# A change to a kernel

A Trainium2 kernel in Tile. Each change is traced through the code before it is run; then its result is given, and at the end why.

## The inputs

From the reference program:

~~~python
D_MODEL = 1024
BATCH = 1
SEQ = 512
DEPTH = 1
CHUNK = 64
HEAD_DIM = 64
D_RWKV = 512
D_ATT = 512
D_MIX = D_RWKV + D_ATT
N_RWKV_HEADS = D_RWKV // HEAD_DIM
N_ATT_HEADS = D_ATT // HEAD_DIM
LORA_W = 64
LORA_A = 64
N_LEFT_CHUNKS = 8
BAND = (N_LEFT_CHUNKS + 1) * CHUNK
REL_CLIP = 128
N_REL = CHUNK + REL_CLIP
RMS_EPS = 1e-6
GN_EPS = 64e-5
D_SHIFT = 4 * D_RWKV + LORA_W + LORA_A
D_IN = D_SHIFT + 4 * D_ATT
D_MIX_2 = D_MODEL
SSD_WIDTH = D_MIX_2 // 2
SSD_HEAD_DIM = 64
SSD_HEADS = SSD_WIDTH // SSD_HEAD_DIM
SSD_GROUPS = 2
SSD_STATE = 128
SSD_CONV = 4
SSD_CHUNK = 128
ATTN_WIDTH = D_MIX_2 // 4
ATTN_HEAD_DIM = 64
ATTN_HEADS = ATTN_WIDTH // ATTN_HEAD_DIM
ATTN_BLOCK = 128
CONV_WIDTH = D_MIX_2 - SSD_WIDTH - ATTN_WIDTH
CONV_KERNEL = 31
XBC_WIDTH = SSD_WIDTH + 2 * SSD_GROUPS * SSD_STATE
D_IN_2 = SSD_WIDTH + XBC_WIDTH + SSD_HEADS + 3 * ATTN_WIDTH + ATTN_HEADS + 2 * CONV_WIDTH
N_EXPERT_GROUPS = 4
EXPERTS_PER_GROUP = 8
TOP_K = 2
D_EXPERT = 512
def setup_inputs(seed=0):
    out = dict(first_inputs(seed))
    for name, value in second_inputs(seed + 1).items():
        if name != "x":
            out[name + "_2"] = value
    return out
def setup_inputs(seed=0):
    import zlib
    import numpy as np
    out = dict(_drawn_inputs(seed))
    spreads = {}
    factors = {'b_ada': 3.905,
     'w2': 4.417,
     'k_k': 8.0,
     'k_a': 5.31,
     'lnx_g': 4.336,
     'lnx_b': 8.0,
     'q_norm_g': 8.0,
     'k_norm_g': 8.0,
     'rel_bias': 5.151,
     'norm_mix_g_2': 6.496,
     'ssd_conv_b_2': 7.637,
     'ssd_d_2': 200.0,
     'ssd_norm_g_2': 7.919,
     'fox_f_bias_2': 3.531,
     'fox_norm_g_2': 8.0,
     'cm_conv_b_2': 8.0,
     'cm_ln_g_2': 8.0,
     'cm_ln_b_2': 8.0,
     'norm_ffn_g_2': 5.35,
     'b_router_group_2': 8.0,
     'b_router_expert_2': 8.0,
     'final_norm_g_2': 22.637}
    for name, (base, spread) in spreads.items():
        noise = np.random.default_rng([zlib.crc32(name.encode()), seed]).standard_normal(out[name].shape)
        drawn = base * np.exp(spread * noise) if base else spread * noise
        out[name] = jnp.asarray(drawn.astype(out[name].dtype))
    for name, factor in factors.items():
        out[name] = (out[name] * factor).astype(out[name].dtype)
    return out
~~~

## The kernel

This version passes the check below. Parts that the changes do not touch are left out, as marked.

~~~python
from contextlib import ExitStack, contextmanager
from heapq import heappop, heappush
import numpy as np
import concourse.bacc as bacc
import concourse.bass as bass
import concourse.tile as tile
from concourse import mybir
from concourse.bass_utils import run_bass_kernel_spmd
F32 = mybir.dt.float32
F32R = mybir.dt.float32r
I32 = mybir.dt.int32
AF = mybir.ActivationFunctionType
ALU = mybir.AluOpType
AX = mybir.AxisListType
PSUM = bass.MemoryType.PSUM
NT = 4
NEG = -3.0e38
KD = 8
# ... lines 19 to 61 left out
def pack_inputs(i):
# ... lines 63 to 94 left out
    tiles = lambda w: np.ascontiguousarray(w.reshape(8, 128, -1, 128).transpose(2, 1, 0, 3))
# ... lines 96 to 101 left out
    a["wout2"] = tiles(i["w_out_2"][0])
# ... lines 103 to 120 left out
    for q, (_, v) in enumerate(CONSTS):
        a[f"const{q}"] = v
    a["iota"] = np.ascontiguousarray(np.broadcast_to(np.arange(1024, dtype=np.float32), (128, 1024)))
    wrt = np.concatenate([i["w_router_group_2"][0], i["w_router_expert_2"][0]], axis=1)
    a["wr"] = np.ascontiguousarray(wrt.reshape(8, 128, 36).transpose(1, 0, 2).reshape(128, 288))
    wx = np.empty((32, 12, 128, 1024), np.float32)
    for u, n in enumerate(("w_gate_2", "w_up_2")):
# ... lines 128 to 133 left out
class View:
# ... lines 135 to 142 left out
    def rearrange(self, *a, **k):
        return View(self.ap.rearrange(*a, **k), self.inst)
    def unsqueeze(self, *a):
        return View(self.ap.unsqueeze(*a), self.inst)
    def to_broadcast(self, *a):
        return View(self.ap.to_broadcast(*a), self.inst)
# ... lines 149 to 163 left out
        self.rec, self.name = rec, name
    def __getattr__(self, op):
        return lambda *a, **k: self.rec.add(self.name, op, a, k)
class Recorder:
    ACT_SETS = ({"Exp", "Tanh", "Square", "Copy", "Identity"}, {"Ln", "Exp", "Square", "Copy", "Identity"})
    def __init__(self, tc, areas, banks, where=None):
        self.tc, self.nc = tc, tc.nc
# ... lines 171 to 176 stand in the diff
        self.tensor, self.vector, self.scalar, self.gpsimd, self.sync = (
            Engine(self, n) for n in ("tensor", "vector", "scalar", "gpsimd", "sync"))
    def tile(self, shape, dtype, name="", space="sb", area=None):
        n = 1
        for s in shape[1:]:
            n *= s
        inst = len(self.insts)
        at = self.where[inst] if self.where else 0
        if space == "ps":
            ap = self.banks[at][:shape[0], :n]
            self.insts.append(("ps", n, name, at))
        else:
            area = area or ("r" if dtype == F32R else "i" if dtype == I32 else "f")
            ap = self.areas[area][:shape[0], at:at + n]
            self.insts.append((area, n, name, at))
        if len(shape) == 3:
            ap = ap.rearrange("p (a b) -> p a b", b=shape[2])
        elif len(shape) == 4:
            ap = ap.rearrange("p (a b c) -> p a b c", b=shape[2], c=shape[3])
        return View(ap, inst)
    def load(self, eng, view, top, after=None):
        reg = ("reg", len(self.ops))
        self.add(eng, "values_load", (), {"in_": view, "top": top, "reg": reg, "after": after})
        return reg
    def scatter(self, dram, idx, src, top):
        self.add("gpsimd", "dma_scatter", (dram,), {"in_": src, "idx": idx, "top": top})
    def gather(self, dst, dram, idx):
        self.add("gpsimd", "dma_gather", (dst,), {"in_": dram, "idx": idx})
    def dram(self, ap, name):
        self.insts.append(("d", 0, name, 0))
        return View(ap, len(self.insts) - 1)
    def dram_out(self, ap):
        return self.dram(ap, "out")
    def keep(self, shared):
        self.tail = []
        def walk(v):
            if isinstance(v, View):
                self.tail.append(v)
            elif isinstance(v, dict):
# ... lines 216 to 221 left out
    def adopt(self, shared):
# ... lines 223 to 226 left out
        if isinstance(shared, dict):
# ... lines 228 to 231 left out
    def add(self, eng, op, a, k):
        reads, writes = [], []
        for i, v in enumerate(a):
# ... lines 235 to 241 left out
        if self.joined is not None:
            self.joined.append(len(self.ops))
        if self.ranked:
            self.ranks[len(self.ops)] = len(self.ranks)
        self.ops.append((eng, op, a, k, reads, writes))
    @contextmanager
    def together(self):
        self.joined = []
        yield
        for i in self.joined:
            self.groups[i] = self.joined
        self.joined = None
# ... lines 254 to 258 left out
    def flex(self, *forms):
        eng, op, a, k = forms[0]
        self.add(eng, op, a, k)
        if len(forms) > 1:
            self.forms[len(self.ops) - 1] = [(e, o, aa, kk) + self.ops[-1][4:] for e, o, aa, kk in forms]
    def copy(self, out, in_, scale=None):
        on = ("scalar", "vector")
        f = {"scalar": ("activation", (out, in_, AF.Copy), {} if scale is None else {"scale": scale}),
             "vector": ("tensor_copy", (out, in_), {}) if scale is None else ("tensor_scalar", (out, in_, scale, None, ALU.mult), {}),
             "gpsimd": ("tensor_copy", (out, in_), {}) if scale is None else ("tensor_scalar", (out, in_, scale, None, ALU.mult), {})}
        self.flex(*[(e,) + f[e] for e in on])
    def tt(self, out, a, b, op):
        self.vector.tensor_tensor(out, a, b, op)
    def arrange(self, times=None, far=0, areas=None, fresh=True):
        count = len(self.insts)
        if times is None:
            a, b, far, close = range(len(self.ops)), range(len(self.ops)), FAR, CLOSE
        else:
            (a, b), close = times, min(far, CLOSE_T)
        born, dies, begin, end = [None] * count, [-1] * count, [0.0] * count, [0.0] * count
        for i, o in enumerate(self.ops):
            for v in o[4] + o[5]:
                k = v.inst
                if born[k] is None:
                    born[k], begin[k] = i, a[i]
                dies[k], end[k] = i, max(end[k], b[i])
# ... lines 285 to 291 stand in the diff
            todo = [k for k in range(count) if self.insts[k][0] == area and born[k] is not None and k not in self.adopted]
            long = lambda k: dies[k] - born[k] > LONG
            home_of = [(home[3], home[3] + home[1], born[k], dies[k], begin[k], end[k]) for k, home in self.adopted.items() if home[0] == area]
            first = {}
            def rank(k):
                n = self.insts[k][1]
                c, v = (0, -n) if long(k) else (1, -n) if n >= BIG else (2, born[k])
# ... lines 299 to 301 left out
            def spot(k, q):
                n, f, l, tf, tl = self.insts[k][1], born[k], dies[k], begin[k], end[k]
# ... lines 304 to 316 left out
            def fit():
                m = len(home_of)
                for k in sorted(todo, key=rank):
# ... lines 320 to 324 left out
            if fresh:
                for _ in range(TRIES):
# ... lines 327 to 333 left out
            for q, k in enumerate(todo):
                n = self.insts[k][1]
                box[m + q] = where[k], where[k] + n, born[k], dies[k], begin[k], end[k]
            for _ in range(AGAIN):
                for q, k in enumerate(todo):
# ... lines 339 to 342 left out
    def cost(self, o, warm=True):
# ... lines 344 to 349 left out
        if eng == "tensor":
            passes, m, n, _ = self.mm(o)
# ... lines 352 to 383 left out
    def mm(o):
        if o[1] == "transpose":
            v = o[4][0].ap
            return 1, v.shape[0], 2 * v.shape[0], v.shape[0]
        l, r = o[3]["lhsT"].ap, o[3]["rhs"].ap
        m = n = 1
        for s in l.shape[1:]:
            m *= s
        for s in r.shape[1:]:
            n *= s
        if "float32r" in str(r.dtype):
            return 1, m, n, l.shape[0]
        return 2, m, 2 * n, l.shape[0]
    def shape(self, o):
        _, m, _, rows = self.mm(o)
        size = lambda v: 32 if v <= 32 else 64 if v <= 64 else 128
        return size(rows), size(m)
    def pieces(self, v):
# ... lines 402 to 407 left out
        row = (self.banks[0] if a == "ps" else self.areas[a]).shape[1]
# ... lines 409 to 421 left out
    def depend(self):
        ops, grp = self.ops, self.groups
# ... lines 424 to 440 left out
        for j, o in enumerate(ops):
            preds = {}
            if o[0] == "tensor":
                key = o[5][0].inst
# ... lines 445 to 448 left out
            wr = [x for v in o[5] for x in self.pieces(v)]
# ... lines 450 to 498 left out
        for _ in range(n):
# ... lines 500 to 514 left out
    def schedule(self, need=None):
        ops, grp = self.ops, self.groups
# ... lines 517 to 551 left out
        for k, (a, m, _, _) in enumerate(self.insts):
            if a == "ps" and (first[k] is not None or k in self.adopted):
                lo = 0 if k in self.adopted else first[k]
                hi = n if k in self.adopted or span[k] >= 1 << 30 else first[k] + span[k]
# ... lines 556 to 580 left out
        def seek(k, now):
# ... lines 582 to 586 left out
            key = (a, m, how)
# ... lines 588 to 655 left out
        order = []
# ... lines 657 to 676 left out
        while len(order) < n:
# ... lines 678 to 699 left out
            if e == "scalar" and aset is not None:
                keep = [i for i in cand if self.op(i, e)[1] != "activation" or self.func(self.op(i, e)) in aset]
# ... lines 702 to 705 left out
            if e == "tensor" and shape is not None:
                keep = [i for i in cand if self.shape(ops[i]) == shape]
# ... lines 708 to 721 left out
            for i in grp.get(i, (i,)):
# ... lines 723 to 744 left out
                end = free[e] = t + c
                self.start[i] = t
                if self.kind(i) == "dma":
                    dma_free = max(dma_free, t + 1700) + self.dbytes(i) / RATE
                    end = dma_free
# ... lines 750 to 768 left out
        self.order = order
# ... lines 770 to 772 left out
        self.ops = [self.ops[i] for i in perm]
# ... lines 774 to 776 left out
        self.at = {j: new[i] for j, i in self.at.items()}
        self.ranks = {new[i]: r for i, r in self.ranks.items()}
    def keys(self, lead):
        key = list(self.start)
# ... lines 781 to 784 left out
    def best(self, rounds):
        kept, need = None, None
        for r in range(rounds + 1):
            places = self.schedule(need)
# ... lines 789 to 792 left out
        self.makespan, places, self.order, self.start, self.fin, self.chosen = kept
        return places
    def follow(self, other):
        self.order, self.makespan, self.start, self.fin = other.order, other.makespan, other.start, other.fin
# ... lines 797 to 840 left out
TAIL2 = 3
BIAS = {"vector": 1.6}
PRE, MOREW = 14, "g" * 8 + "f" * 8
AHEAD = 1.5
AHEAD_FROM = 30
LASTN = 1
# ... lines 847 to 850 left out
Y2_ORDER = (6, 7, 0, 1, 2, 3, 4, 5)
# ... lines 852 to 854 left out
ITER = 4
# ... lines 856 to 858 left out
NEXP = 32
WIN = 96
# ... lines 861 to 873 left out
def trace(R, T, off, dbg=None, stop=None):
    def mmps(name="mm", tag="mm", bufs=2, shape=(128, 512)):
        return R.tile(list(shape), F32, name, "ps")
    C = {}
# ... lines 878 to 900 left out
    nhalf = R.tile([128, 8], F32, "nhalf")
    R.gpsimd.memset(nhalf, -0.5)
    th = R.tile([128, 16], F32, "th")
    R.scalar.activation(th, cc, AF.Tanh, scale=0.5)
# ... lines 905 to 914 left out
                R.tensor.matmul(p[32 * j:32 * j + 32], lhsT=C["ident"][0:2, bias[j // 2]:bias[j // 2] + 1].to_broadcast([2, 32]),
                                rhs=rows[:, 512 * (j % 2):512 * (j % 2) + 512], start=True, stop=False, tile_position=(0, 32 * j))
# ... lines 917 to 934 left out
            R.tensor.transpose(p[:, 128 * m:128 * m + 128], r[:, 128 * m:128 * m + 128], C["ident"])
# ... lines 936 to 945 left out
    H = [mat("hhi"), mat("hlo")]
    ALL = slice(0, 512)
    HALF = (slice(0, 256), slice(256, 512))
    def split_h(k, src, G, SH, rx, ts=ALL):
        h = R.tile([128, ts.stop - ts.start], F32, "hf")
        hi, lo = H[0][k][:, ts], H[1][k][:, ts]
        R.vector.scalar_tensor_tensor(h, src[:, ts], G, rx, ALU.mult, ALU.mult)
        R.scalar.activation(hi, h, AF.Identity, bias=SH)
# ... lines 954 to 957 left out
        R.tensor.matmul(p, lhsT=C["ones"], rhs=tot, start=True, stop=True)
# ... lines 959 to 961 left out
        R.scalar.activation(o, o, AF.Exp, scale=-0.5)
        return o
    quads = R.tile([128, 1], F32, "quads")
    R.vector.tensor_reduce(quads, C["ident"].rearrange("p (q r) -> p q r", r=32)[:, :, 0], AX.X, ALU.add)
    tot = None
    for k in range(KD):
# ... lines 968 to 971 left out
        tot = sq
# ... lines 973 to 993 left out
    def wsplit(src, n=1024, raw=None):
        if raw is None:
            raw = load([128, n], src, "wraw")
        hi = R.tile([128, n], F32R, "whi")
        R.copy(hi, raw)
        lo = R.tile([128, n], F32R, "wlo")
        R.tt(lo, raw, hi.bitcast(F32), ALU.subtract)
        return hi, lo
    def proj_k(p, hi, lo, k, ks=range(KD), first=0, ts=ALL):
        a, b = (t[:, 128 * (k - first):128 * (k - first) + 128] for t in (hi, lo))
        R.tensor.matmul(p, lhsT=a, rhs=H[0][k][:, ts], start=(k == ks[0]), stop=False)
        R.tensor.matmul(p, lhsT=a, rhs=H[1][k][:, ts], start=False, stop=False)
        R.tensor.matmul(p, lhsT=b, rhs=H[0][k][:, ts], start=False, stop=(k == ks[-1]))
    def proj_c(src, ks=range(KD)):
        hi, lo = wsplit(src)
# ... lines 1009 to 1045 left out
        R.scalar.activation(o, p, AF.Copy, scale=om[:, j:j + 1])
# ... lines 1047 to 1050 left out
    def head_sums(p, sq):
        hi, lo = R.tile([128, 512], F32R, "sqh"), R.tile([128, 512], F32R, "sql")
        R.copy(hi, sq)
        R.tt(lo, sq, hi.bitcast(F32), ALU.subtract)
        R.tensor.matmul(p, lhsT=bdr, rhs=hi, start=True, stop=False)
        R.tensor.matmul(p, lhsT=bdr, rhs=lo, start=False, stop=True)
# ... lines 1057 to 1080 left out
    HS = (slice(0, 64), slice(64, 128))
# ... lines 1082 to 1092 left out
            R.tensor.transpose(p[:, 128 * q:128 * q + 128], src[:, 2 * q:2 * q + 2].rearrange("p c n -> p (c n)"), C["ident"])
        v = p[:, 0:64 * NC].rearrange("p (q h n) -> p q h n", h=2, n=64)
        return [(h, g, v[HS[g], :, h]) for h in range(2) for g in range(2)]
    def rwkv_unit(lane, pr, half, kx, kk, vx, rx, gx, st_):
# ... lines 1097 to 1099 left out
        ts = slice(W * half, W * half + W)
        kx, kk, vx, rx, gx = (v3(t[:, ts]) for t in (kx, kk, vx, rx, gx))
        mm = R.tensor.matmul
        p = rps("pz")[:, :W]
        mm(p, lhsT=wa2[0:64, cs_], rhs=tw[:, ts], start=True, stop=True)
        sth = t256("sth")
        R.scalar.activation(sth, v3(p), AF.Tanh, scale=0.5, bias=hw0[:, c1])
# ... lines 1107 to 1116 left out
        R.scalar.activation(Ei, cm, AF.Exp, scale=-1.0)
# ... lines 1118 to 1122 left out
        mm(p, lhsT=wa2[64:128, cs_], rhs=wa[64:128, ts], start=True, stop=True)
        ath = t256("ath")
        R.scalar.activation(ath, v3(p), AF.Tanh, scale=0.5, bias=ha0[:, c1])
# ... lines 1126 to 1154 left out
            R.tensor.transpose(pt[:, 128 * c:128 * c + 128], BK[:, c], C["ident"])
# ... lines 1156 to 1194 left out
            R.tensor.transpose(flat(pf), fl(Tm), C["ident"])
# ... lines 1196 to 1244 left out
        Y = view(rps("py"), 64)
        for o, whole, w in ((p, True, slice(128, 192)), (Y, False, slice(64, 128))):
# ... lines 1247 to 1252 left out
        S = st_[0] if st_ else None
# ... lines 1254 to 1257 left out
        S2 = R.tile([128, 64], F32, "S")
# ... lines 1259 to 1288 left out
        mm(p, lhsT=C["bd"], rhs=fl(rk), start=True, stop=True)
# ... lines 1290 to 1292 left out
        R.scalar.activation(gth, gx, AF.Tanh, scale=0.5)
# ... lines 1294 to 1308 left out
        R.scalar.activation(kk, kx, AF.Square, scale=Pc["k_k"][:, c1])
# ... lines 1310 to 1313 left out
        R.scalar.activation(kk, kk, AF.Exp, scale=-0.5)
# ... lines 1315 to 1333 left out
    def qk_norm(j, g, name):
# ... lines 1335 to 1339 left out
        ps = mmps("pss")
# ... lines 1341 to 1343 left out
        R.scalar.activation(sq, sq, AF.Exp, scale=-0.5)
# ... lines 1345 to 1359 left out
    def scores(parts, h, qt, n):
        Q, K, L = parts
        ts = slice(128 * qt, 128 * qt + 128)
        S = mmps("S")[:, :n]
        R.tensor.matmul(S, lhsT=Q[h][:, ts], rhs=K[h][:, :n], start=True, stop=False)
        R.tensor.matmul(S, lhsT=Q[h][:, ts], rhs=L[h][:, :n], start=False, stop=True)
# ... lines 1366 to 1369 left out
        R.vector.tensor_tensor_reduce(P_, S, bias, 1.0, NEG, ALU.add, ALU.max, accum_out=mx)
        R.vector.tensor_scalar(mx, mx, -1.0, None, ALU.mult)
        sm = R.tile([128, 1], F32, "sm")
        R.scalar.activation(P_, P_, AF.Exp, bias=mx, accum_out=sm)
# ... lines 1374 to 1379 left out
            R.tensor.transpose(pt[:, 128 * c:128 * c + 128], src[:, 128 * c:128 * c + 128], C["ident"])
# ... lines 1381 to 1396 left out
        R.scalar.activation(sg, p, AF.Tanh, scale=0.5)
# ... lines 1398 to 1425 left out
        for _ in att_stream():
# ... lines 1427 to 1430 left out
    Yd = R.dram(T["yscr"], "Yd")
# ... lines 1432 to 1435 left out
    A = {}
    def ada_stream():
        r = yield from ada(0, 2048, [0, 1])
        A["g"] = R.tile([128, 16], F32, "G1")
# ... lines 1440 to 1471 left out
    def token_product(lhi, llo, tiles, n, done, ts=(range(NT),)):
        ps = [mmps("tp")[:, :n] for _ in range(NT)]
        parts = [(wsplit(src, nk * n), nk) for src, nk in tiles] if len(ts) > 1 else [(src, nk) for src, nk in tiles]
        for some in ts:
            k = 0
            for w, nk in parts:
                hi, lo = w if len(ts) > 1 else wsplit(w, nk * n)
# ... lines 1479 to 1488 left out
    def spread(r, j, name, n=2):
        o = R.tile([128, 512 * n], F32, name)
        for q in range(n):
            p = mmps("sp")
            R.tensor.matmul(p, lhsT=C["ident"][0:r.shape[0], 32 * (j + q):32 * (j + q) + 1].to_broadcast([r.shape[0], 128]), rhs=r, start=True, stop=True)
            R.copy(o[:, 512 * q:512 * q + 512], p)
        return o
    def out_product(yk, ks, w, gate, x, done, tail):
        H[:] = [mat("yhi"), mat("ylo")]
        for k in ks:
            split(H[0][k], H[1][k], yk[k])
        src = lambda m: w[m].rearrange("p k c -> p (k c)")
        def add(m, p, ts):
            R.vector.scalar_tensor_tensor(x[m][:, ts], p[:, ts], gate[:, m:m + 1], x[m][:, ts], ALU.mult, ALU.add)
            done(m, ts)
        for m in range(KD - tail):
            add(m, proj_c(src(m), ks), ALL)
        last = range(KD - tail, KD)
        parts = {m: (mmps(), *wsplit(src(m))) for m in last}
        for ts in HALF:
            for m in last:
                p, hi, lo = parts[m]
                for k in ks:
                    proj_k(p[:, ts], hi, lo, k, ks, ts=ts)
        for ts in HALF:
            for m in last:
                add(m, parts[m][0], ts)
    vec = load([128, 64], T["vec"], "vec")
    wr = R.tile([128, 8, 36], F32, "wr")
    R.sync.dma_start(wr.rearrange("p k c -> p (k c)"), T["wr"])
    G3, SH3 = A["f"]
    p = mmps("lgb")[:, :36]
    for k in range(KD):
        R.tensor.matmul(p, lhsT=SH3[:, k:k + 1].to_broadcast([128, 128]), rhs=wr[:, k], start=(k == 0), stop=(k == KD - 1))
    lgb = R.tile([128, 36], F32, "lgb")
    R.tt(lgb, p, vec[:, 28:64], ALU.add)
    R.tt(wr, wr, G3.unsqueeze(2).to_broadcast([128, 8, 36]), ALU.mult)
    x1 = []
    for m in range(KD):
        x1.append(R.tile([128, 512], F32, "x1"))
        R.sync.dma_start(x1[m], T["xt"][m])
    tot = [None, None]
    def squares(m, ts):
        sq = R.tile([128, ts.stop - ts.start], F32, "xsq")
        R.scalar.activation(sq, x1[m][:, ts], AF.Square)
        if ts != ALL:
            h = HALF.index(ts)
            R.tt(sq, sq, tot[h], ALU.add)
            tot[h] = sq
        else:
            if m:
                R.tt(sq, sq, whole[0], ALU.add)
            whole[0] = sq
            tot[:] = [sq[:, h] for h in HALF]
    whole = [None]
# ... lines 1544 to 1552 left out
    for ts, part in zip(HALF, tot):
# ... lines 1554 to 1560 left out
    y2 = [y2s[:, k] for k in range(4)] + [y2f[:, k] for k in range(2)] + y2c
# ... lines 1562 to 1572 left out
    sp = R.tile([128, NT, 12], F32, "sp")
    R.vector.scalar_tensor_tensor(sp, arg, -1.0, arg, ALU.mult, ALU.min)
    R.scalar.activation(sp, sp, AF.Exp)
    R.scalar.activation(sp, sp, AF.Ln, bias=1.0)
# ... lines 1577 to 1599 left out
        R.scalar.activation(u, p, AF.Identity, scale=cw4[:, j, 3:4], bias=cb4[:, j:j + 1])
# ... lines 1601 to 1611 left out
        R.scalar.activation(zs, p, AF.Tanh, scale=0.5)
# ... lines 1613 to 1633 left out
                R.tensor.transpose(pt[:, 128 * j:128 * j + 128], xc[j][:, ts], C["ident"])
# ... lines 1635 to 1641 left out
                R.tensor.transpose(pt[:, 128 * g:128 * g + 128], Bc[g][:, ts], C["ident"])
# ... lines 1643 to 1696 left out
            pt = mmps("yt")
            for j in range(4):
                R.tensor.transpose(pt[:, 128 * j:128 * j + 128], yc[:, 128 * j:128 * j + 128], C["ident"])
# ... lines 1700 to 1718 left out
        R.tensor.transpose(pt, cum, C["ident"])
# ... lines 1720 to 1726 left out
                R.tensor.matmul(p[:, 128 * t:128 * t + 128], lhsT=C["ident"][0:16, r:r + 1].to_broadcast([16, 128]), rhs=cT, start=True, stop=True)
# ... lines 1728 to 1755 left out
            pt = mmps("yt")[:, 0:256]
            for j in range(2):
                R.tensor.transpose(pt[:, 128 * j:128 * j + 128], o[:, 128 * j:128 * j + 128], C["ident"])
# ... lines 1759 to 1761 left out
    def cnv_stream():
# ... lines 1763 to 1788 left out
        for j in range(2):
            R.tensor.matmul(p, lhsT=C["ones"], rhs=vs[j], start=(j == 0), stop=(j == 1))
# ... lines 1791 to 1798 left out
        for j in range(2):
            R.tensor.matmul(p, lhsT=C["ones"], rhs=sq[j], start=(j == 0), stop=(j == 1))
# ... lines 1801 to 1803 left out
        R.scalar.activation(rv, rv, AF.Exp, scale=-0.5)
        for j in range(2):
# ... lines 1806 to 1809 left out
            R.tt(y2[6 + j], sq[j], vs[j], ALU.mult)
        yield
    three = [ssd_stream(), fox_stream(), cnv_stream()]
    run([(three[i], w, 1) for i, w in B_ORDER])
    if stop == "y2":
        for k in range(KD):
            dbg("y2", (k, slice(None)), y2[k])
        return
    loaded = []
# ... lines 1819 to 1850 stand in the diff
        for t in range(NT):
            p = mmps("tr")
            for k in range(4):
                R.tensor.transpose(p[:, 128 * k:128 * k + 128], x1[4 * h + k][:, 128 * t:128 * t + 128], C["ident"])
            R.copy(xs_[t][:, 512 * h:512 * h + 512], p)
    for t in range(NT):
# ... lines 1857 to 1882 stand in the diff
        m = t_([NT], name + "m")
        R.vector.tensor_reduce(m, v, AX.X, ALU.max)
        e = t_([NT, n], name + "e")
        R.tt(e, v, m.unsqueeze(2).to_broadcast([128, NT, n]), ALU.is_equal)
        R.tt(e, e, C["desc"][:, 8 - n:].unsqueeze(1).to_broadcast([128, NT, n]), ALU.mult)
        mm = t_([NT], name + "mm")
        R.vector.tensor_reduce(mm, e, AX.X, ALU.max)
        o = t_([NT, n], name + "o")
        R.tt(o, e, mm.unsqueeze(2).to_broadcast([128, NT, n]), ALU.is_equal)
        return m, o
    lgg = lg[:, :, 0:4]
    gm, og = first_max(lgg, 4, "g")
    ge = t_([NT, 4], "ge")
    R.tt(ge, lgg, gm.unsqueeze(2).to_broadcast([128, NT, 4]), ALU.subtract)
# ... lines 1897 to 1902 left out
    og4 = og.unsqueeze(3).to_broadcast([128, NT, 4, 8])
    R.tt(v4(e4), v4(lg[:, :, 4:36]), og4, ALU.mult)
# ... lines 1905 to 1910 left out
    wts = t_([2, NT], "wts")
# ... lines 1912 to 1917 left out
    R.tt(wts[:, 0], den, pg, ALU.mult)
    R.tt(wts[:, 1], wts[:, 0], ex, ALU.mult)
    OH = []
    for o in (o1, o2):
        oh = t_([NT, 32], "oh")
        R.tt(v4(oh), og4, o.unsqueeze(2).to_broadcast([128, NT, 4, 8]), ALU.mult)
# ... lines 1924 to 1931 left out
    R.tensor.matmul(prk[:, 0:128], lhsT=C["tris"], rhs=As.rearrange("p t e -> p (t e)"), start=True, stop=False)
    R.tensor.matmul(prk[:, 32:128], lhsT=C["ones"], rhs=Ac[:, 0:3].rearrange("p t e -> p (t e)"), start=False, stop=True)
    R.tensor.matmul(prk[:, 128:160], lhsT=C["ones"], rhs=Ac[:, 3], start=True, stop=True)
    cnt = t_([32], "cnt")
    R.vector.tensor_copy(cnt, prk[:, 128:160])
    one32 = t_([32], "one32")
    R.gpsimd.memset(one32, 1.0)
    st0 = t_([32], "st0")
    R.vector.tensor_tensor_scan(st0, one32, cnt, 0.0, ALU.mult, ALU.add)
    R.tt(st0, st0, cnt, ALU.subtract)
    posm = t_([NT, 32], "posm")
    R.tt(posm, prk[:, 0:128].rearrange("p (t e) -> p t e", t=4), st0.unsqueeze(1).to_broadcast([128, NT, 32]), ALU.add)
    pos = t_([2, NT], "pos")
    for j in range(2):
        R.tt(OH[j], OH[j], posm, ALU.mult)
        R.vector.tensor_reduce(pos[:, j], OH[j], AX.X, ALU.add)
    posi = t_([2 * NT], "posi", I32)
    R.vector.tensor_copy(posi, pos.rearrange("p j t -> p (j t)"))
    rel = []
    for e in range(NEXP - LASTN, NEXP):
        rel.append(t_([2, NT], "rel"))
        R.vector.tensor_scalar(rel[-1], pos, st0[:, e:e + 1], None, ALU.subtract)
        if e < NEXP - 1:
            far = t_([2, NT], "far")
            R.vector.tensor_scalar(far, rel[-1], cnt[:, e:e + 1], 4096.0, ALU.is_ge, ALU.mult)
            R.tt(rel[-1], rel[-1], far, ALU.add)
    sti = t_([32], "sti", I32)
    R.vector.tensor_copy(sti, st0)
    def slot_table(start, count, n, name, parts):
        o = t_([n], name)
        place = C["slot" if parts == 1 else f"place{parts}"].to_broadcast([128, n])
        R.tt(o, place, count, ALU.is_ge)
        R.vector.scalar_tensor_tensor(o, o, 4096.0, start, ALU.mult, ALU.add)
        R.tt(o, o, place, ALU.add)
        oi = t_([n], name + "i", I32)
        if parts == 1:
            R.vector.tensor_copy(oi, o)
        else:
# ... lines 1970 to 1976 stand in the diff
        R.vector.scalar_tensor_tensor(xw, cnt, c + 0.5, xw, ALU.is_ge, ALU.add)
    xin = t_([32], "xin")
    R.vector.tensor_tensor_scan(xin, one32, xw, 0.0, ALU.mult, ALU.add)
    xex = t_([32], "xex")
    R.tt(xex, xin, xw, ALU.subtract)
    wide = lambda v: v.unsqueeze(1).to_broadcast([128, MORE, 32])
    ix = C["iota"][:, 0:MORE]
    iw = ix.unsqueeze(2).to_broadcast([128, MORE, 32])
# ... lines 1985 to 1994 left out
    R.vector.tensor_scalar(off1, xex, -float(WIN), float(WIN), ALU.mult, ALU.add)
    iwin = t_([MORE], "iwin")
    R.vector.tensor_scalar(iwin, ix, float(WIN), None, ALU.mult)
    tmp = t_([32], "xtmp")
    R.tt(tmp, st0, off1, ALU.add)
# ... lines 2000 to 2002 left out
    R.tt(tmp, cnt, off1, ALU.subtract)
# ... lines 2004 to 2006 left out
    R.vector.tensor_copy(xei[:, 0:MORE], pick(C["iota"][:, 0:32], "xe"))
# ... lines 2008 to 2010 left out
    slx = [slot_table(xst, xct, MORE, "slx", n) for n in (2, 4)]
    io = R.tile([128, 1024], F32, "io")
    R.sync.dma_start(io, T["iota"])
    hs = R.tile([128, KD, 1024 + WIN], F32, "hs", area="g")
    R.gpsimd.memset(hs[:, :, 1024:], 0.0)
    tid = R.tile([128, NT, 2], F32, "tid")
    for t in range(NT):
        R.vector.tensor_scalar(tid[:, t], C["slot"].to_broadcast([128, 2]), 128.0 * t, None, ALU.add)
# ... lines 2019 to 2033 stand in the diff
            xr = R.tile([128, 1024], F32, "xr")
            R.gather(xr, Xd, tok[:, g:g + 1])
            for h in range(2):
                p = mmps("hs")
                for k in range(4):
                    R.tensor.transpose(p[:, 128 * k:128 * k + 128], xr[:, 512 * h + 128 * k:512 * h + 128 * k + 128], C["ident"])
                for k in range(4 * h, 4 * h + 4):
                    o, i = hs[:, k, lo + 128 * g:lo + 128 * g + 128], p[:, 128 * k - 512 * h:128 * k - 512 * h + 128]
                    gk, sk = G3[:, k:k + 1], SH3[:, k:k + 1]
                    R.flex(("scalar", "activation", (o, i, AF.Identity), {"scale": gk, "bias": sk}),
                           ("vector", "tensor_scalar", (o, i, gk, sk, ALU.mult, ALU.add), {}))
    g2, g4 = R.tile([128, 512], F32, "gf2"), R.tile([128, 256], F32, "gf4")
    for q in range(2):
        p = mmps("sp")
        R.tensor.matmul(p, lhsT=C["ident"][0:64, 32 * q:32 * q + 1].to_broadcast([64, 128]), rhs=S["gf"], start=True, stop=True)
        R.copy(g2[HS[q]], p[HS[q]])
        for n in range(2):
# ... lines 2051 to 2077 stand in the diff
        next(work[e])
        if h and e not in lasts:
            for _ in work[e]:
                pass
    total, rows = [], []
    for t in range(NT):
# ... lines 2084 to 2103 stand in the diff
            R.tt(a[:, c], a[:, c], p, ALU.add)
        last_norm(R, T, t, a, b, fg, nhalf)
    return dict(C=C, hs=hs, xei=xei, slx=slx, Yd=Yd, xs=xs_, posi=posi, wts=wts, g2=g2, g4=g4, fg=fg, nhalf=nhalf)
class Rings:
    def __init__(self, R, loaded, more):
        self.R, self.ring, self.at = R, list(loaded) + [None] * len(more), len(loaded)
        self.area = [None] * len(loaded) + list(more)
    def load(self, src):
        i = self.at % len(self.ring)
        self.at += 1
        if self.ring[i] is None:
            self.ring[i] = self.R.tile([128, 1024], F32, "xraw", area=self.area[i])
        self.R.sync.dma_start(self.ring[i], src)
        return self.ring[i]
def expert_code(R, C, hs, Yd, rings, g2, g4):
    bank = lambda name: R.tile([128, 512], F32, name, "ps")
    window = lambda ap, v: ap[:, :, bass.ds(v, WIN)]
    up, gate = slice(0, 64), slice(64, 128)
# ... lines 2122 to 2129 stand in the diff
            R.scalar.activation(hw, rows, AF.Copy)
        else:
            R.scalar.activation(hw, rows.dyn(R.load("scalar", start, top, after=last[0]), window), AF.Copy)
            last[0] = len(R.ops) - 1
        p, p4 = bank("pg"), bank("pg4")[:, 0:256]
        for q in range(0, 8, 2):
            g, u = piece(q), piece(q + 1)
            for kk in range(2):
                k, c = q + kk, 512 * kk
                with R.together():
                    for o, w in ((up, u), (gate, g)):
                        mm(p[o], lhsT=hw[:, k, 0:64], rhs=w[:, c:c + 512], start=(k == 0), stop=(k == KD - 1), tile_position=(0, o.start))
            for kk in range(2):
                k = q + kk
                with R.together():
                    for n, o in enumerate(quarters):
                        c = 512 * kk + 256 * (n % 2)
                        mm(p4[o], lhsT=hw[:, k, 64:96], rhs=(u, g)[n // 2][:, c:c + 256], start=(k == 0), stop=(k == KD - 1), tile_position=(0, o.start))
        pt = bank("pt")[:, 0:384]
        for src, n, at in ((p, 512, 0), (p4, 256, 256)):
            hid = R.tile([128, n], F32, "hid")
            R.scalar.activation(hid[gate], src[gate], AF.Tanh, scale=0.5)
            R.vector.scalar_tensor_tensor(hid[up], hid[gate], 1.0, src[gate], ALU.add, ALU.mult)
            R.vector.scalar_tensor_tensor(hid[up], hid[up], 0.5, src[up], ALU.mult, ALU.mult)
            for k in range(n // 128):
                R.tensor.transpose(pt[:, at + 64 * k:at + 64 * k + 64], hid[up, 128 * k:128 * k + 128], C["ident"][0:64, 0:64])
        d = R.tile([128, 384], F32, "d")
# ... lines 2157 to 2177 stand in the diff
            for k in (pair, pair + 1):
                with R.together():
                    for n, o in enumerate((up, gate)):
                        mm(py[o], lhsT=part(k)[0], rhs=w[k - pair][:, 512 * n:512 * n + 512], start=(k == 0), stop=(k == 3), tile_position=(0, o.start))
            for k in (pair, pair + 1):
                with R.together():
                    for n, o in enumerate(quarters):
                        mm(py4[o], lhsT=part(k)[1], rhs=w[k - pair][:, 256 * n:256 * n + 256], start=(k == 0), stop=(k == 3), tile_position=(0, o.start))
        yield
# ... lines 2187 to 2193 stand in the diff
def overflow(R, T, S):
    at = lambda ap, i: ap[:, bass.ds(i, 1)]
    xei, slx = S["xei"], S["slx"]
    one = R.tile([128, 3], I32, "one")
    R.vector.tensor_copy(one[:, 0:1], xei[:, MORE:2 * MORE].dyn("i", at))
    for n in range(2):
        R.vector.tensor_copy(one[:, n + 1:n + 2], slx[n].dyn("i", at))
    e = R.load("sync", xei[0:1, 0:MORE].dyn("i", at), 31)
    rings = Rings(R, [], "g" * 8 + "f" * 4)
    piece = lambda q: rings.load(Lazy(e, lambda v: T["wx"][bass.ds(v, 1), q].rearrange("e p c -> (e p) c")))
    for _ in expert_code(R, S["C"], S["hs"], S["Yd"], rings, S["g2"], S["g4"])(piece, one[0:1, 0:1], [one[:, 1:2], one[:, 2:3]]):
        pass
def finish(R, T, S):
    for t in range(NT):
        a, b = R.tile([128, 1024], F32, "ya", area="g"), R.tile([128, 1024], F32, "yb", area="g")
        R.gather(a, S["Yd"], S["posi"][:, t:t + 1])
        R.gather(b, S["Yd"], S["posi"][:, NT + t:NT + t + 1])
        R.vector.scalar_tensor_tensor(a, a, S["wts"][:, 0, t:t + 1], S["xs"][t], ALU.mult, ALU.add)
        R.vector.scalar_tensor_tensor(a, b, S["wts"][:, 1, t:t + 1], a, ALU.mult, ALU.add)
        last_norm(R, T, t, a, b, S["fg"], S["nhalf"])
def last_norm(R, T, t, a, b, fg, nhalf):
    ss = R.tile([128, 1], F32, "ss")
    R.scalar.activation(b, a, AF.Square, accum_out=ss)
    R.vector.tensor_scalar(ss, ss, 1.0 / 1024, 1e-6, ALU.mult, ALU.add)
    rs = R.tile([128, 1], F32, "rs")
    R.gpsimd.tensor_tensor(rs, ss, nhalf[:, :1], ALU.pow)
    o = R.dram_out(T["out"][128 * t:128 * t + 128])
    for h in range(0, 1024, 512):
        c = slice(h, h + 512)
        R.vector.scalar_tensor_tensor(a[:, c], a[:, c], rs, fg[:, c], ALU.mult, ALU.mult)
        R.sync.dma_start(o[:, c], a[:, c])
def build(tc, T, off, dbg=None, stop=None):
    nc = tc.nc
    with ExitStack() as st:
        pool = st.enter_context(tc.tile_pool(name="sb", bufs=1))
        psum = st.enter_context(tc.tile_pool(name="psum", bufs=1, space=PSUM))
        dpool = st.enter_context(tc.tile_pool(name="dr", bufs=1, space=bass.MemoryType.DRAM))
        st.enter_context(tc.manual_schedule())
        T = dict(T)
        T["yscr"] = dpool.tile([1024, 1024], F32, name="yscr")[:]
# ... lines 2234 to 2237 left out
        banks = [psum.tile([128, 512], F32, name=f"ps{i}", tag=f"ps{i}") for i in range(8)]
        def phase(body, kept=None, vals=None):
            def record(where, perm=None):
                R = Recorder(tc, areas, banks, where)
                S = body(R, R.adopt(kept))
                R.keep(S)
                R.at = {i: i for i in range(len(R.ops))}
                if perm is not None:
                    R.permute(perm)
                return R, S
            def replace(R, where, perm, lead, far):
                key = R.keys(lead)
                order = sorted(R.order, key=lambda i: key[i])
                for area in list(areas):
# ... lines 2252 to 2259 left out
                    else:
                        if area == "f":
                            key, order = R.start, R.order
# ... lines 2263 to 2265 left out
            R, S = record(None)
            where, perm, plan = R.arrange(), None, None
            for step in (None,) + ROUNDS:
                if step:
                    where, perm = replace(*plan[:3], *step)
                R, S = record(where, perm)
                ps = R.best(ITER)
                if plan is None or R.makespan < plan[0].makespan:
                    plan = R, where, perm, [p if t[0] == "ps" else w for p, w, t in zip(ps, where, R.insts)]
            R, S = record(plan[3], plan[2])
# ... lines 2276 to 2279 left out
        R1, S = phase(lambda R, _: trace(R, T, off, (lambda *a: dbg(R, *a)) if dbg else None, stop))
# ... lines 2281 to 2283 left out
        R1, S = phase(lambda R, S: moe(R, T, S), S)
# ... lines 2285 to 2292 left out
def kernel(**inputs):
    a, off = pack_inputs(inputs)
    nc = bacc.Bacc("TRN2", target_bir_lowering=False, num_devices=1)
    T = {}
    feed = {}
    for k, v in a.items():
        v = np.ascontiguousarray(v)
        n = f"in_{k}_dram"
        T[k] = nc.dram_tensor(n, v.shape, mybir.dt.from_np(v.dtype), kind="ExternalInput").ap()
# ... lines 2302 to 2308 left out
~~~

## The check

Each version is built for the chip and then run in the instruction-level simulator with its race detector on. The run must end, and the outputs must be finite and agree with the reference within bounds. A version can fail by a data race, a semaphore race, a deadlock, NaN or inf, wrong values, a read of memory that it has not written, or a refusal by the build. The simulator fills memory that was never written with NaN and refuses most reads of bytes that still belong to an earlier tile. Tile gives a tile its slot at its first write; tiles of one tag take their slots in the order in which the code first writes them, while other ready work may be reordered; a deadlock over slots is found when the kernel is built. The race detector takes semaphore waits and drains, with what follows from them, as order. Queue order serves between TensorE's matmuls and transposes, except in the row-tile case below; on another engine it does not order a compute instruction's write after an earlier compute instruction's read, whatever the distance. It also counts as data races, when nothing orders them, two engines on one PSUM bank and 32-partition quadrant, reads included; two matmuls from different row tiles of one tiling mode into one bank and quadrant; and two Pool instructions in which different Q7 cores both read or both write the same 16 partitions, the cores being counted from each operand's start partition. A wait on an engine's compute instruction covers its earlier compute instructions. Most reads of SBUF or PSUM bytes last written under another tensor's name are refused, padding included.

## Change 1, to the kernel above

~~~diff
--- before.py
+++ after.py
@@ -171,6 +171,7 @@
         self.areas, self.banks, self.where = areas, banks, where
         self.ops, self.insts = [], []
         self.adopted, self.tail, self.vals = {}, [], None
+        self.once = False
         self.forms = {}
         self.groups, self.joined = {}, None
         self.ranks, self.ranked = {}, False
@@ -285,7 +286,9 @@
         for v in self.tail:
             dies[v.inst], end[v.inst] = len(self.ops), 1e12
         for k in self.adopted:
-            born[k], dies[k], begin[k], end[k] = 0, len(self.ops), 0.0, 1e12
+            born[k], begin[k] = 0, 0.0
+            if not self.once:
+                dies[k], end[k] = len(self.ops), 1e12
         where = list(self.where) if self.where else [0] * count
         for area in areas or self.areas:
             width = self.areas[area].shape[1]
@@ -1819,32 +1822,46 @@
     for p in expert_pieces()[1][:PRE]:
         loaded.append(R.tile([128, 1024], F32, "xraw"))
         R.sync.dma_start(loaded[-1], T["wx"][p])
-    plg = [mmps("lg")[0:36, 0:256] for _ in HALF]
-    def to_router(m, ts):
-        squares(m, ts)
-        for h, part in enumerate(HALF):
-            if ts in (ALL, part):
-                R.tensor.matmul(plg[h], lhsT=wr[:, m], rhs=x1[m][:, part], start=(m == 0), stop=(m == KD - 1))
-    out_product(y2, Y2_ORDER, T["wout2"], A["g"][:, 8:], x1, to_router, TAIL2)
+    out_product(y2, Y2_ORDER, T["wout2"], A["g"][:, 8:], x1, squares, TAIL2)
     if stop == "x2":
         for m in range(KD):
             dbg("x2", (m, slice(None)), x1[m])
         return
+    keep = ("ident", "ones", "desc", "iota", "slot", "place2", "part2", "place4", "part4", "tris")
+    return dict(C={k: C[k] for k in keep}, loaded=loaded, x1=x1, tot=tot, wr=wr, lgb=lgb, G3=G3, SH3=SH3, gf=A["gf"][0:64], nhalf=nhalf)
+def expert_pieces():
+    order = sorted([(e, h) for e in range(NEXP) for h in range(2)], key=lambda x: x[0] + (AHEAD if x[1] and x[0] >= AHEAD_FROM else 0.5 * x[1]))
+    return order, [(e, q) for e, h in order for q in (range(8, 12) if h else range(8))]
+def moe(R, T, S):
+    R.once = True
+    C, x1, tot, G3, SH3, nhalf = (S[k] for k in ("C", "x1", "tot", "G3", "SH3", "nhalf"))
+    HS = (slice(0, 64), slice(64, 128))
+    order, pieces = expert_pieces()
+    rings = Rings(R, S["loaded"], MOREW)
+    Yd = R.dram(T["yscr"], "Yd")
+    def mmps(name):
+        return R.tile([128, 512], F32, name, "ps")
     prs = mmps("rs")
     for t in range(NT):
         R.tensor.matmul(prs[:, t:t + 1], lhsT=tot[t // 2][:, 128 * (t % 2):128 * (t % 2) + 128], rhs=C["ones"][:, 0:1], start=True, stop=True)
     rs = R.tile([128, NT], F32, "rs")
     R.vector.tensor_scalar(rs, prs[:, 0:NT], 1.0 / 1024, 1e-6, ALU.mult, ALU.add)
     R.gpsimd.tensor_tensor(rs, rs, nhalf[:, :NT], ALU.pow)
+    plg = mmps("lg")[:, 0:256]
+    HALF = (slice(0, 256), slice(256, 512))
+    for m in range(KD):
+        with R.together():
+            for h, ts in enumerate(HALF):
+                R.tensor.matmul(plg[64 * h:64 * h + 36], lhsT=S["wr"][:, m], rhs=x1[m][:, ts], start=(m == 0), stop=(m == KD - 1), tile_position=(0, 64 * h))
     lgT = R.tile([36, 512], F32, "lgT")
     for h, ts in enumerate(HALF):
-        R.copy(lgT[:, ts], plg[h])
+        R.copy(lgT[:, ts], plg[64 * h:64 * h + 36])
     p = mmps("lgt")[:, 0:36 * NT]
     for t in range(NT):
         R.tensor.transpose(p[:, 36 * t:36 * t + 36], lgT[:, 128 * t:128 * t + 128], C["ident"][0:36, 0:36])
     lg = R.tile([128, NT, 36], F32, "lg")
     R.tt(lg, p.rearrange("p (t e) -> p t e", t=NT), rs.unsqueeze(2).to_broadcast([128, NT, 36]), ALU.mult)
-    R.tt(lg, lg, lgb.unsqueeze(1).to_broadcast([128, NT, 36]), ALU.add)
+    R.tt(lg, lg, S["lgb"].unsqueeze(1).to_broadcast([128, NT, 36]), ALU.add)
     Xd = R.dram(T["xscr"], "Xd")
     xs_ = [R.tile([128, 1024], F32, "x2") for _ in range(NT)]
     for h in range(2):
@@ -1857,26 +1874,6 @@
         xn = R.tile([128, 1024], F32, "xn")
         R.copy(xn, xs_[t], rs[:, t:t + 1])
         R.sync.dma_start(Xd[128 * t:128 * t + 128], xn)
-    keep = ("ident", "ones", "desc", "iota", "slot", "place2", "part2", "place4", "part4", "tris")
-    return dict(C={k: C[k] for k in keep}, loaded=loaded, lg=lg, xs=xs_, Xd=Xd, G3=G3, SH3=SH3, gf=A["gf"][0:64], nhalf=nhalf)
-def expert_pieces():
-    order = sorted([(e, h) for e in range(NEXP) for h in range(2)], key=lambda x: x[0] + (AHEAD if x[1] and x[0] >= AHEAD_FROM else 0.5 * x[1]))
-    return order, [(e, q) for e, h in order for q in (range(8, 12) if h else range(8))]
-def moe(R, T, S):
-    C, lg, xs_, Xd, G3, SH3, nhalf = (S[k] for k in ("C", "lg", "xs", "Xd", "G3", "SH3", "nhalf"))
-    HS = (slice(0, 64), slice(64, 128))
-    order, pieces = expert_pieces()
-    rings = Rings(R, S["loaded"], MOREW)
-    Yd = R.dram(T["yscr"], "Yd")
-    def mmps(name):
-        return R.tile([128, 512], F32, name, "ps")
-    def spread(r, name):
-        o = R.tile([128, 1024], F32, name)
-        for q in range(2):
-            p = mmps("sp")
-            R.tensor.matmul(p, lhsT=C["ident"][0:64, 32 * q:32 * q + 1].to_broadcast([64, 128]), rhs=r, start=True, stop=True)
-            R.copy(o[:, 512 * q:512 * q + 512], p)
-        return o
     def t_(shape, name, dt=F32):
         return R.tile([128] + shape, dt, name)
     def first_max(v, n, name):
@@ -1970,7 +1967,6 @@
             R.vector.tensor_scalar(oi, o, float(parts), C[f"part{parts}"], ALU.mult, ALU.add)
         return oi
     sl2, sl4 = (slot_table(st0, cnt, 32, "sl", n) for n in (2, 4))
-    sl1 = slot_table(st0[:, NEXP - LASTN:], cnt[:, NEXP - LASTN:], LASTN, "sl", 1)
     xw = t_([32], "xw")
     R.vector.tensor_scalar(xw, cnt, WIN + 0.5, None, ALU.is_ge)
     for c in range(2 * WIN, 512, WIN):
@@ -2019,15 +2015,15 @@
     for lo, hi in ((0, 128), (128, 384), (384, 640), (640, 1024)):
         SS = []
         for t in range(NT):
-            for j in range(2):
-                a = R.tile([128, hi - lo], F32, "SS")
-                R.vector.tensor_scalar(a, io[:, lo:hi], pos[:, j, t:t + 1], None, ALU.is_equal)
-                SS.append(a)
+            a = R.tile([128, hi - lo], F32, "SS")
+            R.vector.tensor_scalar(a, io[:, lo:hi], pos[:, 0, t:t + 1], None, ALU.is_equal)
+            R.vector.scalar_tensor_tensor(a, io[:, lo:hi], pos[:, 1, t:t + 1], a, ALU.is_equal, ALU.add)
+            SS.append(a)
         n = (hi - lo) // 128
         p = mmps("tok")
         for g in range(n):
-            for q in range(2 * NT):
-                R.tensor.matmul(p[:, 2 * g:2 * g + 2], lhsT=SS[q][:, 128 * g:128 * g + 128], rhs=tid[:, q // 2], start=(q == 0), stop=(q == 2 * NT - 1))
+            for q in range(NT):
+                R.tensor.matmul(p[:, 2 * g:2 * g + 2], lhsT=SS[q][:, 128 * g:128 * g + 128], rhs=tid[:, q], start=(q == 0), stop=(q == NT - 1))
         tok = R.tile([128, n], I32, "tok")
         R.vector.tensor_copy(tok.unsqueeze(2), p[:, 0:2 * n].rearrange("p (g c) -> p g c", c=2)[:, :, 0:1])
         for g in range(n):
@@ -2051,27 +2047,29 @@
             o = slice(64 * q + 32 * n, 64 * q + 32 * n + 32)
             R.copy(g4[o], p[o, 256 * n:256 * n + 256])
     expert = expert_code(R, C, hs, Yd, rings, g2, g4)
-    plain = lambda: spread(S["gf"], "gfb")
     tiles = {p: t for p, t in zip(pieces, S["loaded"])}
     def piece(e, q):
         return tiles[e, q] if (e, q) in tiles else rings.load(T["wx"][e, q])
-    work = [expert(lambda q, e=e: piece(e, q), sti[0:1, e:e + 1] if e else None, [sl2[:, e:e + 1], sl4[:, e:e + 1]] if e < NEXP - LASTN else [sl1[0:WIN, e - NEXP + LASTN:e - NEXP + LASTN + 1]],
-                   min(512 * e, 1023), plain if e >= NEXP - LASTN else None) for e in range(NEXP)]
+    lasts = range(NEXP - LASTN, NEXP)
+    work = [expert(lambda q, e=e: piece(e, q), sti[0:1, e:e + 1] if e else None, [sl2[:, e:e + 1], sl4[:, e:e + 1]], min(512 * e, 1023), e in lasts) for e in range(NEXP)]
     fg = R.tile([128, 1024], F32, "fg")
     R.sync.dma_start(fg, T["rows"][1:2].to_broadcast([128, 1024]))
-    lasts = range(NEXP - LASTN, NEXP)
     places = {}
     def find_places():
         for t in range(NT):
             for q, e in enumerate(lasts):
-                m = [R.tile([128, WIN], F32, "sel") for _ in range(2)]
-                for j in range(2):
-                    R.vector.tensor_scalar(m[j], C["iota"][:, 0:WIN], rel[q][:, j, t:t + 1], wts[:, j, t:t + 1], ALU.is_equal, ALU.mult)
-                R.tt(m[0], m[0], m[1], ALU.add)
-                p = mmps("sel")[0:WIN, 0:128]
-                R.tensor.transpose(p, m[0], C["ident"])
-                places[e, t] = R.tile([WIN, 128], F32, "selt")
-                R.copy(places[e, t], p)
+                both = []
+                for at, w in ((0, 64), (64, 32)):
+                    m = [R.tile([128, 2, w], F32, "sel") for _ in range(2)]
+                    slots = C["iota"][:, at:at + w].unsqueeze(1).to_broadcast([128, 2, w])
+                    for j in range(2):
+                        R.vector.tensor_scalar(m[j], slots, rel[q][:, j, t:t + 1], wts[:, j, t:t + 1], ALU.is_equal, ALU.mult)
+                    R.tt(m[0], m[0], m[1], ALU.add)
+                    p = mmps("sel")[0:2 * w, 0:128]
+                    R.tensor.transpose(p, m[0].rearrange("p n w -> p (n w)"), C["ident"])
+                    both.append(R.tile([2 * w, 128], F32, "selt"))
+                    R.copy(both[-1], p)
+                places[e, t] = both
     for e, h in order:
         if (e, h) == (SEL_AT, 0):
             find_places()
@@ -2084,20 +2082,23 @@
         a, b = R.tile([128, 1024], F32, "ya", area="g"), R.tile([128, 1024], F32, "yb", area="g")
         R.gather(a, Yd, posi[:, t:t + 1])
         R.gather(b, Yd, posi[:, NT + t:NT + t + 1])
-        R.copy(a, a, wts[:, 0, t:t + 1])
+        R.vector.scalar_tensor_tensor(a, a, wts[:, 0, t:t + 1], xs_[t], ALU.mult, ALU.add)
         R.vector.scalar_tensor_tensor(a, b, wts[:, 1, t:t + 1], a, ALU.mult, ALU.add)
         rows.append((a, b))
     HALVES = [slice(0, 512), slice(512, 1024)]
     for t in range(NT):
         total.append([mmps("sum") for c in HALVES])
-        for p, c in zip(total[t], HALVES):
-            R.tensor.matmul(p, lhsT=C["ident"], rhs=xs_[t][:, c], start=True, stop=False)
     for e in lasts:
-        ys = next(work[e])
+        ys, yt = next(work[e])
         next(work[e], None)
         for t in range(NT):
-            for p, c in zip(total[t], HALVES):
-                R.tensor.matmul(p, lhsT=places[e, t], rhs=ys[:, c], start=False, stop=(e == NEXP - 1))
+            at2, at4 = places[e, t]
+            for h in range(2):
+                r = slice(64 * h, 64 * h + 64)
+                R.tensor.matmul(total[t][h], lhsT=at2[r], rhs=ys[r], start=(e == lasts[0]), stop=False)
+            for h in range(2):
+                r = slice(32 * h, 32 * h + 32)
+                R.tensor.matmul(total[t][h], lhsT=at4[r], rhs=yt[r], start=False, stop=(e == NEXP - 1))
     for t in range(NT):
         a, b = rows[t]
         for p, c in zip(total[t], HALVES):
@@ -2122,8 +2123,7 @@
     quarters = [slice(32 * g, 32 * g + 32) for g in range(4)]
     mm = R.tensor.matmul
     last = [None]
-    def expert(piece, start, idx, top=1023, whole=None):
-        gfb = whole() if whole else None
+    def expert(piece, start, idx, top=1023, last_one=False):
         hw = R.tile([128, KD, WIN], F32, "hw")
         rows = hs[:, :, 0:top + WIN]
         if start is None:
@@ -2157,21 +2157,6 @@
         R.copy(d, pt)
         part = lambda k: (d[:, 64 * k:64 * k + 64], d[:, 256 + 64 * (k % 2) + 32 * (k // 2):288 + 64 * (k % 2) + 32 * (k // 2)])
         yield
-        if whole:
-            py = [bank("py")[0:WIN], bank("py")[0:WIN]]
-            for k in range(4):
-                w = piece(8 + k)
-                for n in range(2):
-                    with R.together():
-                        for o, l in zip((slice(0, 64), slice(64, WIN)), part(k)):
-                            mm(py[n][o], lhsT=l, rhs=w[:, 512 * n:512 * n + 512], start=(k == 0), stop=(k == 3), tile_position=(0, o.start))
-            yield
-            ys = R.tile([WIN, 1024], F32, "ysw")
-            for n in range(2):
-                R.tt(ys[:, 512 * n:512 * n + 512], py[n], gfb[0:WIN, 512 * n:512 * n + 512], ALU.mult)
-            yield ys
-            R.scatter(Yd, idx[0], ys, 1023)
-            return
         py, py4 = bank("py"), bank("py4")[:, 0:256]
         for pair in (0, 2):
             w = [piece(8 + k) for k in (pair, pair + 1)]
@@ -2187,7 +2172,13 @@
         ys, ys4 = R.tile([128, 512], F32, "ys"), R.tile([128, 256], F32, "ys4")
         R.tt(ys, py, g2, ALU.mult)
         R.tt(ys4, py4, g4, ALU.mult)
-        yield
+        if last_one:
+            yt = R.tile([64, 512], F32, "yt")
+            for n, o in enumerate(quarters):
+                R.tt(yt[32 * (n // 2):32 * (n // 2) + 32, 256 * (n % 2):256 * (n % 2) + 256], py4[o], g4[o], ALU.mult)
+            yield ys, yt
+        else:
+            yield
         R.scatter(Yd.rearrange("r (h c) -> (r h) c", h=2), idx[0], ys, 2047)
         R.scatter(Yd.rearrange("r (h c) -> (r h) c", h=4), idx[1], ys4, 4095)
     return expert
~~~

### Trace

1. Hunks in order.
- Recorder gains `self.once = False`.
- `arrange`: an adopted instance gets the whole-phase death only when `once` is false.
- `trace` loses `plg`, `prs`, `rs`, `lg`, `xs_` and `Xd`. It now keeps `x1`, `tot`, `wr` and `lgb`, and `moe` does that work. The router logits use one bank at partitions 0:36 and 64:100.
- `spread` and `sl1` go.
- `SS`: four summed one-hot tiles replace eight.
- `work` passes `e in lasts`, and `lasts` moves up.
- `find_places` makes two `selt` tiles per `t`.
- The final sum takes `xs_` on VectorE, and `total` receives K=64 and K=32 matmuls.
- `expert` loses the `whole` branch and gains `yt`.

2. Liveness. Does an adopted tile needed after `moe` die too soon? The tail loop first sets `dies[v.inst], end[v.inst] = len(self.ops), 1e12`. The adopted loop then touches only `born` and `begin` when `once` holds. `moe` returns `C` and `nhalf`, which are adopted, so they sit in the tail and live on. `overflow` reads C, hs, xei, slx, Yd, g2 and g4; `finish` reads Yd, xs, posi, wts, fg and nhalf. All are in the return dict. `R.once = True` is in the body, which `record` runs before `R.arrange()`. Those later recorders start with `once` false.

3. Can freed adopted bytes be overwritten early? `x1[m]` is last read by the router matmuls and by the transposes into `xs_`, and each read raises `dies`. `loaded` tiles rewritten by `Rings.load` raise `dies` as well, because `o[4] + o[5]` covers writes. `depend` works on `self.pieces`, addresses of the shared areas, though its body is left out. The printed lifetime lines give no early reuse.

4. Names. `squares` takes `(m, ts)`, which is how `done(m, ts)` calls it. After the TAIL2 = 3 halves, `tot[0]` and `tot[1]` are 256-wide tiles. `prs` for t=0 reads `tot[0][:, 0:128]`, for t=1 `tot[0][:, 128:256]`, and for t=3 `tot[1][:, 128:256]`. "ones" and "ident" are in `keep`. `mmps(name)`, `HALF` and `HS` are defined in `moe`. `t_` is defined before `first_max` uses it, and the moved part does not use it. `Xd` is created in `moe`, written there and gathered there. The bodies of `keep` and `adopt` are partly left out; lists such as `loaded` and a 3-D tile such as `lg` already crossed this boundary.

5. Router bank. For m=0 both matmuls have `start=True`, one on partitions 0:36 and one on 64:100. By the Trainium skill's PSUM page, a first matmul clears the bank's `has_written` bits, not its data, over the quadrants it writes: quadrants 0-1 for h=0 and 2-3 for h=1. Neither clears the bits of the other's sum. The two are column tiles of one row tile (K=128), and that page allows column tiles in one bank on disjoint partitions. M=36 fits a 64-column tile at 0 or 64, as `tile_position=(0, 64 * h)` says. m=7 stops both.

6. Reads of that bank: `R.copy(lgT[:, ts], plg[64 * h:64 * h + 36])` reads 64:100 and writes 0:36, single-input, on ScalarE or VectorE. Partitions 36:64 and 100:128 are not read, so unwritten PSUM does not leak. `lgT` is fully written before its transposes.

7. One-hots. `scalar_tensor_tensor(a, io, pos1, a, is_equal, add)` is elementwise in place after the write to `a`. A token's two positions differ, so values are 0 or 1. `tid[:, q]` for q=0..3 is the token number, with start at q=0 and stop at q=3. Each slot keeps one token number, the same sum as eight matmuls gave.

8. `expert` yields. For the last e, `next` at (31,0) stops after the gate work and at (31,1) stops after the down matmuls. The third `next` computes `ys`, `ys4`, `yt` and yields the pair; the fourth runs both scatters and ends. For other experts the `for _ in work[e]` loop drains everything. In `overflow`, `last_one` defaults to False, so a bare yield follows. `idx` now has two entries for every expert, and `sl2[:, 31:32]` exists because those tables have 32 columns. The scatters use 2047 and 4095 as for the others.

9. Gathers before the last scatter: `a` and `b` are recorded before the last scatter, as they were before the change. `Yd`'s first contents lie in omitted lines, and neither the gather nor its position moved. The last expert's share still enters through `total` alone, not twice.

10. `yt` layout. n=0: py4[0:32] goes to yt[0:32, 0:256]. n=1: py4[32:64] goes to yt[0:32, 256:512]. n=3: py4[96:128] goes to yt[32:64, 256:512]. Quarter n holds output columns 256n onwards, so rows 0:32 hold columns 0..511 and rows 32:64 hold 512..1023. `g4` is copied at the same offset `256 * n` in each half q, so the gate matches. Each op has one PSUM and one SBUF input, so VectorE's two-PSUM-input limit is not met. All 64x512 elements are written.

11. Selection layout. For (at=0, w=64), `m` is [128, 2, 64], both copies alike, so the transpose gives [128, 128] with slots 0..63 twice. For (64, 32), [64, 128] holds slots 64..95 twice. `rel` for e=31 is `pos - st0`; other experts' rows are negative and match no slot. Both scalars are fp32 columns.

12. `total`. h=0: at2[0:64] with ys[0:64], columns 0..511, start. h=1: at2[64:128] with ys[64:128], columns 512..1023, start, in another bank. Then at4[0:32] with yt[0:32] goes into bank h=0, and at4[32:64] with yt[32:64] into bank h=1. Start partitions of lhsT and rhs agree. LASTN=1, so `lasts[0]` is 31 and stop falls on the K=32 matmul. No explicit tile position is given; `mm(p, lhsT=wa2[64:128, cs_], rhs=wa[64:128, ts], ...)` shows an upper row half being inferred. Residual: `xs_` is now added once in the `scalar_tensor_tensor`, and the ident matmuls are gone.

13. Do row tiles collide? In bank h=1 the first matmul is on rows 64..127 in 64-row mode, the second on rows 32..63 in 32-row mode. They are different row tiles on all four quadrants of one bank. The check counts different row tiles of one tiling mode, and these are two modes. The Trainium skill's TensorE page says matmuls start and complete in program order, which puts start=True first. Within a mode each bank sees a single row tile: at2 h=0 and at2 h=1 write different banks, and so do the at4 pair. This stays the thinnest place, should the detector take row tiles across modes as unordered.

14. Banks: eight `sum` tiles as before, now first written after `ys` and `yt` have drained py and py4, so pressure is lower. SBUF: `x1` overlaps `xs_` for a while, and `once` frees it; the total cannot be formed from the printed lines.

15. Weighing. No certain fault was met. The riskiest new access is the pair of row-tiled matmuls into `total[t][1]`, closed by `r = slice(64 * h, 64 * h + 64)` against `r = slice(32 * h, 32 * h + 32)`: two tiling modes, in queue order. Second are space and the M=36 column tile at 64. A pass is the forecast, with a race in that bank as the main alternative.

Verdict before the run: it passes the check (chance of passing: 75 in 100).

### Result

The version passed the check. It also gave the right result on a Trainium2 chip.

## Why change 1 passed

A near version failed with a data race:

~~~text
PsumBankConflict: PSUM bank conflict (core 0): PE WRITE(ps2_72) and the earlier PE WRITE(ps2_72) both use PSUM bank 2, partitions 0-31, and nothing orders them: the earlier instruction is PE instruction #6199 and engine PE is only synchronized with PE instructions through #6196. PSUM collision: two Tensor Engine matmuls from different row tiles (stationary operands at SBUF partitions 0 and 32, tiling mode 32x128) write the same PSUM bank quadrant (partitions 0-127 and 0-127) without ordering. The PE array runs different row tiles of one tiling mode concurrently; on trn2 this is NRT error 1004 (PSUM_COLLISION) at 4 or more fp32 columns per matmul and silently wrong sums at 1-2 columns.
[cut]
~~~

From that version to this one (the hunks that bear on the fault; 3 others are left out):

~~~diff
--- before.py
+++ after.py
@@ -2090,5 +2090,5 @@
         total.append([mmps("sum") for c in HALVES])
     for e in lasts:
-        ys, ys4 = next(work[e])
+        ys, yt = next(work[e])
         next(work[e], None)
         for t in range(NT):
@@ -2097,7 +2097,7 @@
                 r = slice(64 * h, 64 * h + 64)
                 R.tensor.matmul(total[t][h], lhsT=at2[r], rhs=ys[r], start=(e == lasts[0]), stop=False)
-            for g in range(4):
-                r, c = slice(32 * g, 32 * g + 32), slice(256 * (g % 2), 256 * (g % 2) + 256)
-                R.tensor.matmul(total[t][g // 2][:, c], lhsT=at4[r], rhs=ys4[r], start=False, stop=(g % 2 == 1 and e == NEXP - 1))
+            for h in range(2):
+                r = slice(32 * h, 32 * h + 32)
+                R.tensor.matmul(total[t][h], lhsT=at4[r], rhs=yt[r], start=False, stop=(e == NEXP - 1))
     for t in range(NT):
         a, b = rows[t]
@@ -2173,5 +2173,11 @@
         R.tt(ys, py, g2, ALU.mult)
         R.tt(ys4, py4, g4, ALU.mult)
-        yield ys, ys4
+        if last_one:
+            yt = R.tile([64, 512], F32, "yt")
+            for n, o in enumerate(quarters):
+                R.tt(yt[32 * (n // 2):32 * (n // 2) + 32, 256 * (n % 2):256 * (n % 2) + 256], py4[o], g4[o], ALU.mult)
+            yield ys, yt
+        else:
+            yield
         R.scatter(Yd.rearrange("r (h c) -> (r h) c", h=2), idx[0], ys, 2047)
         R.scatter(Yd.rearrange("r (h c) -> (r h) c", h=4), idx[1], ys4, 4095)
~~~

The likeliest break was the last expert's sum into `total[t][h]`. Its 32-row part now reads `lhsT=at4[r], rhs=yt[r]` with `r = slice(32 * h, 32 * h + 32)`, so within the 32-row mode the stationary operand at partition 0 writes only `total[t][0]` and the one at partition 32 only `total[t][1]`, which are separate bank tiles.

The near version looped `for g in range(4)` and wrote `total[t][g // 2][:, c]` from `at4[r]` at partition `32 * g`. Rows 0 and 32 thus both wrote `total[t][0]`. The message names exactly that: stationary operands at partitions 0 and 32, tiling mode 32x128, one bank, partitions 0-127. Disjoint columns `c` did not help, because the conflict is counted per bank and quadrant.

What makes the repair possible is `yt`: it stacks the quarters so that each 32-row block holds a full 512-column half.

The remaining pair in `total[t][1]`, `at2[64:128]` then `at4[32:64]`, comes from different tiling modes. The message limits concurrency to "different row tiles of one tiling mode", and this version passed both the check and the chip.

The trace in hindsight. The forecast was right. Steps 10, 12 and 13 decided it: the `yt` layout, the bank per `h`, and one row tile per bank within each mode. The result settles step 13's doubt about row tiles across modes in the checker, and step 14's unformed space total.

Step 14's "eight `sum` tiles" is 4 × 2 = 8, correct. 

Steps 3, 4 and 9 rested partly on left-out lines (`depend`, `keep`, `adopt`, the first contents of `Yd`).

To carry over. When a product is split into row-tiled matmuls by slicing the contraction partitions, list each matmul's stationary start partition, tiling mode and output bank. Two different row tiles of one mode must not write one bank and quadrant without ordering, even at disjoint columns.
